# A change to a kernel

A Trainium2 kernel in Tile. Each change is traced through the code before it is run; then its result is given, and at the end why.

## The inputs

From the reference program:

~~~python
D_MODEL = 1024
BATCH = 1
SEQ = 512
DEPTH = 2
D_PLE = 256
HEAD_DIM = 64
N_HEADS_SGU = 4
N_HEADS_RET = 6
N_HEADS_FOX = 6
W_SGU = N_HEADS_SGU * HEAD_DIM
W_RET = N_HEADS_RET * HEAD_DIM
W_FOX = N_HEADS_FOX * HEAD_DIM
D_MIX = W_SGU + W_RET + W_FOX
CHUNK = 128
D_FF = 4 * D_MODEL
CONV_WIDTH = 3
ROPE_BASE = 10000.0
RMS_EPS = 1e-6
IN_SPLIT_SIZES = (W_SGU, W_SGU, W_RET, W_RET, W_RET, W_RET, W_FOX, W_FOX, W_FOX, N_HEADS_FOX)
N_IN = sum(IN_SPLIT_SIZES)
IN_SPLIT_POINTS = tuple(int(v) for v in np.cumsum(IN_SPLIT_SIZES)[:-1])
kernel_name = "hymba_style_sgu_retention_fox_block"
_drawn_inputs = setup_inputs
def setup_inputs(seed: int = 0) -> dict:
    key = jax.random.key(seed)
    ks = jax.random.split(key, 24)
    f32 = jnp.float32
    def nrm(k, shape, scale):
        return jax.random.normal(k, shape, f32) * scale
    def gain(k, shape):
        return 1.0 + 0.05 * jax.random.normal(k, shape, f32)
    return {
        "x": nrm(ks[0], (BATCH, SEQ, D_MODEL), 1.0),
        "p": nrm(ks[1], (DEPTH, BATCH, SEQ, D_PLE), 1.0),
        "positions": jnp.broadcast_to(jnp.arange(SEQ, dtype=jnp.int32)[None, :], (BATCH, SEQ)),
        "mix_pre_g": gain(ks[2], (DEPTH, D_MODEL)),
        "w_in": nrm(ks[3], (DEPTH, D_MODEL, N_IN), D_MODEL ** -0.5),
        "sgu_v_g": gain(ks[4], (DEPTH, N_HEADS_SGU, HEAD_DIM)),
        "sgu_w": nrm(ks[5], (DEPTH, N_HEADS_SGU, CHUNK, CHUNK), CHUNK ** -0.5),
        "sgu_b": 1.0 + 0.01 * jax.random.normal(ks[6], (DEPTH, N_HEADS_SGU, CHUNK), f32),
        "fox_b_f": 3.0 + 0.5 * jax.random.normal(ks[7], (DEPTH, N_HEADS_FOX), f32),
        "w_o": nrm(ks[8], (DEPTH, D_MIX, D_MODEL), D_MIX ** -0.5),
        "mix_post_g": gain(ks[9], (DEPTH, D_MODEL)),
        "ffn_pre_g": gain(ks[10], (DEPTH, D_MODEL)),
        "w_gate": nrm(ks[11], (DEPTH, D_MODEL, D_FF), D_MODEL ** -0.5),
        "w_up": nrm(ks[12], (DEPTH, D_MODEL, D_FF), D_MODEL ** -0.5),
        "conv_w": nrm(ks[13], (DEPTH, CONV_WIDTH, D_FF), CONV_WIDTH ** -0.5),
        "conv_b": nrm(ks[14], (DEPTH, D_FF), 0.01),
        "w_down": nrm(ks[15], (DEPTH, D_FF, D_MODEL), D_FF ** -0.5),
        "ffn_post_g": gain(ks[16], (DEPTH, D_MODEL)),
        "ple_pre_g": gain(ks[17], (DEPTH, D_MODEL)),
        "w_ple_gate": nrm(ks[18], (DEPTH, D_MODEL, D_MODEL), D_MODEL ** -0.5),
        "w_ple_proj": nrm(ks[19], (DEPTH, D_PLE, D_MODEL), D_PLE ** -0.5),
        "ple_post_g": gain(ks[20], (DEPTH, D_MODEL)),
    }
def setup_inputs(seed=0):
    import zlib
    import numpy as np
    out = dict(_drawn_inputs(seed))
    spreads = {}
    factors = {'sgu_v_g': 94.059, 'sgu_b': 200.0, 'conv_b': 8.0, 'ple_pre_g': 4.199, 'fox_b_f': 26.28}
    for name, (base, spread) in spreads.items():
        noise = np.random.default_rng([zlib.crc32(name.encode()), seed]).standard_normal(out[name].shape)
        drawn = base * np.exp(spread * noise) if base else spread * noise
        out[name] = __import__('jax').numpy.asarray(drawn.astype(out[name].dtype))
    for name, factor in factors.items():
        out[name] = (out[name] * factor).astype(out[name].dtype)
    return out
~~~

## The kernel

This version passes the check below. Lines that stand in the diff are not repeated here, as marked.

~~~python
from contextlib import ExitStack
import numpy as np
import concourse.bass as bass
import concourse.tile as tile
from concourse import mybir
F32 = mybir.dt.float32
F32R = mybir.dt.float32r
BF16 = mybir.dt.bfloat16
I32 = mybir.dt.int32
AF = mybir.ActivationFunctionType
ALU = mybir.AluOpType
AX = mybir.AxisListType
P = 128
D = 1024
S = 512
NCH = 4
DEPTH = 2
KB = 8
DFF = 4096
NIN = 3206
EPS = 1e-6
# ... lines 22 to 27 stand in the diff
    left = Decimal("6.28318530717958647692528676655900576839433879875021")
    parts = []
    for k in range(4):
        m, e = math.frexp(float(left))
        q = math.floor(m * 64) / 64 if k < 3 else m
        c = float(np.float32(math.ldexp(q, e)))
        parts.append(c)
        left -= Decimal(c)
    parts.append(float(np.float32(float(left))))
    return parts
def constants():
    idx = np.arange(P, dtype=np.float64)
    lg = np.log(1.0 - 2.0 ** (-5.0 - np.arange(6, dtype=np.float64)))
    diff = idx[None, :] - idx[:, None]
    decay = np.where(diff >= 0, np.exp(lg[:, None, None] * np.maximum(diff, 0.0)), 0.0) / 8.0
    qdec = np.exp(lg[:, None] * (idx + 1.0))
    kdec = np.exp(lg[:, None] * (P - 1.0 - idx)) / 8.0
    cd = np.exp(lg * P)
    hf = np.repeat(np.arange(2), 64)
    c = {}
    c["ident"] = np.eye(P)
    c["decay"] = decay.transpose(1, 0, 2).reshape(P, 6 * P)
    c["qdec"] = np.stack([qdec[2 * p + hf] for p in range(3)], 1).reshape(P, 3 * P)
    c["kdec"] = kdec.T
    c["cd"] = np.stack([cd[2 * p + hf] for p in range(3)], 1)
    c["invf"] = (10000.0 ** (-np.arange(32, dtype=np.float64) / 32))[np.arange(P) % 32][:, None]
    c["cum"] = np.concatenate([(idx[:, None] <= idx[None, :]).astype(np.float64), np.ones((P, 384))], 1)
    c["mask"] = np.where(idx[None, :] <= idx[:, None], 0.0, -1e30)
# ... lines 56 to 82 stand in the diff
    ident = const("ident")
    invf = const("invf")
    posi = wk("posi", dt=I32)
    G.dma_start(out=posi, in_=a["positions"][0:1, :].to_broadcast([P, S]))
    mask = wk("mask", (P, P))
    G.dma_start(out=mask, in_=a["c_mask"])
    decay = const("decay")
    qdec = const("qdec")
# ... lines 91 to 102 stand in the diff
        V.tensor_copy(ang, posi)
        V.tensor_scalar(out=ang, in0=ang, scalar1=invf[:, 0:1], scalar2=None, op0=ALU.mult)
        V.tensor_scalar(out=n, in0=ang, scalar1=float(1.0 / (2.0 * np.pi)), scalar2=ROUND, op0=ALU.mult, op1=ALU.add)
        V.tensor_scalar(out=n, in0=n, scalar1=-ROUND, scalar2=None, op0=ALU.add)
        for part in two_pi_parts():
            V.scalar_tensor_tensor(out=ang, in0=n, scalar=-part, in1=ang, op0=ALU.mult, op1=ALU.add)
        V.tensor_scalar(out=ang, in0=ang, scalar1=3.1415925, scalar2=-3.1415925, op0=ALU.min, op1=ALU.max)
        A.activation(sinT, ang, AF.Sin)
        V.scalar_tensor_tensor(out=n, in0=ang, scalar=-1.0, in1=ang, op0=ALU.mult, op1=ALU.max)
        V.tensor_scalar(out=n, in0=n, scalar1=-1.0, scalar2=float(np.pi / 2), op0=ALU.mult, op1=ALU.add)
        A.activation(cosT, n, AF.Sin)
    def rstd(parts, n, width=1, eng=None):
        e = eng or V
        vh = small("vh", width)
        if len(parts) == 2:
            e.tensor_tensor(out=vh, in0=parts[0], in1=parts[1], op=ALU.add)
            src = vh
        else:
            src = parts[0]
        e.tensor_scalar(out=vh, in0=src, scalar1=0.5 / n, scalar2=0.5 * EPS, op0=ALU.mult, op1=ALU.add)
        y = small("y", width)
        yi = y.bitcast(I32)
        e.tensor_scalar(out=yi, in0=vh.bitcast(I32), scalar1=1, scalar2=None, op0=ALU.logical_shift_right)
        e.tensor_scalar(out=yi, in0=yi, scalar1=-1, scalar2=MAGIC, op0=ALU.mult, op1=ALU.add)
        t = small("t", width)
        for _ in range(3):
            if width == 1:
                e.tensor_scalar(out=t, in0=y, scalar1=y[:, 0:1], scalar2=vh[:, 0:1], op0=ALU.mult, op1=ALU.mult)
                e.tensor_scalar(out=y, in0=t, scalar1=1.5, scalar2=y[:, 0:1], op0=ALU.subtract, op1=ALU.mult)
            else:
                e.tensor_tensor(out=t, in0=y, in1=y, op=ALU.mult)
                e.tensor_tensor(out=t, in0=t, in1=vh, op=ALU.mult)
# ... lines 135 to 146 stand in the diff
        r = rstd([ss], D)
        for hf in range(2):
            cs = slice(hf * 512, hf * 512 + 512)
            h = wk("h")
            V.scalar_tensor_tensor(out=h, in0=x[:, c, cs], scalar=r[:, 0:1], in1=g[:, cs], op0=ALU.mult, op1=ALU.mult)
            ps = bank("hps")
            for k in range(4):
                T.transpose(ps[:, k * P:(k + 1) * P], h[:, k * P:(k + 1) * P], ident)
            pv = ps.rearrange("p (k t) -> p k t", k=4)
            ks, ts = slice(hf * 4, hf * 4 + 4), slice(c * P, c * P + P)
            split(hT[:, 0, ks, ts], hT[:, 1, ks, ts], pv)
    def post_chunk(c, halves, g):
        ss, fg = [], []
        for hf, src in enumerate(halves):
            s1 = small("s1", 1)
            A.activation(junk()[:, 0:512], src, AF.Square, accum_out=s1)
            f = wk("fg")
            V.tensor_tensor(out=f, in0=src, in1=g[:, hf * 512:hf * 512 + 512], op=ALU.mult)
            ss.append(s1)
            fg.append(f)
        r = rstd(ss, D)
        for hf in range(2):
# ... lines 169 to 180 stand in the diff
            split(t[:, 0, :], t[:, 1, :], raw[:, hf * 512:hf * 512 + 512])
            ts.append(t)
        return lambda k, i: ts[k // 4][:, i, (k % 4) * P:(k % 4) * P + P]
    def tm_units(w, row, col, n, nk):
        units = []
        for k in range(0, nk, 2):
# ... lines 187 to 193 stand in the diff
                units.append(t)
        return units
    def mm3(ps, l_hi, l_lo, r_hi, r_lo, first, last):
        T.matmul(ps, lhsT=l_hi, rhs=r_hi, start=first, stop=False)
        T.matmul(ps, lhsT=l_hi, rhs=r_lo, start=False, stop=False)
        T.matmul(ps, lhsT=l_lo, rhs=r_hi, start=False, stop=last)
    def tm_mm(ps, act, k, c, u, n, first, last):
        ts = slice(c * P, c * P + P)
        mm3(ps[:, 0:n], act[:, 0, k, ts], act[:, 1, k, ts], u[:, 0, 0:n], u[:, 1, 0:n], first, last)
    def fm_mm(ps, act, w, t0, t1):
        for k in range(KB):
            mm3(ps[:, t0:t1], w(k, 0), w(k, 1), act[:, 0, k, t0:t1], act[:, 1, k, t0:t1], k == 0, k == KB - 1)
    def tm_chunk_major(act, units, n, done):
        nk = len(units)
        for c in range(NCH):
            ps = bank()
            for k in range(nk):
                tm_mm(ps, act, k, c, units[k], n, k == 0, k == nk - 1)
            done(c, ps)
    def to_concat(cc, blk, o):
        ps = bank("cps")
        for c in range(NCH):
            T.transpose(ps[:, c * P:(c + 1) * P], o[:, c * P:(c + 1) * P], ident)
# ... lines 217 to 238 stand in the diff
        ps = bank("sbps")
# ... lines 240 to 246 stand in the diff
        def uv_done(c, ps):
            A.activation(au[:, c, :], ps[:, 0:256], AF.Gelu_apprx_tanh)
            A.activation(av[:, c, :], ps[:, 256:512], AF.Gelu_apprx_tanh)
        tm_chunk_major(hT, tm_units(w_in, 0, C_U, 512, KB), 512, uv_done)
        tm_chunk_major(hT, tm_units(w_in, 0, C_RV, 384, KB), 384, lambda c, ps: V.tensor_copy(rv[:, c, :], ps[:, 0:384]))
        ss = small("ss16", 16, bufs=2)
        for hf in range(2):
            sq = wk("sq")
            src = a16[:, 1536 + hf * 512:1536 + hf * 512 + 512]
            A.activation(sq, src, AF.Square)
            V.tensor_reduce(out=ss[:, hf * 8:hf * 8 + 8], in_=sq.rearrange("p (g d) -> p g d", d=64), axis=AX.X, op=ALU.add)
        r16 = rstd([ss], 64, 16)
        for c in range(NCH):
            v3 = av[:, c, :].rearrange("p (h d) -> p h d", h=4)
            V.tensor_tensor(out=v3, in0=v3, in1=r16[:, c * 4:c * 4 + 4].unsqueeze(2).to_broadcast([P, 4, 64]), op=ALU.mult)
            V.tensor_tensor(out=av[:, c, :], in0=av[:, c, :], in1=gv, op=ALU.mult)
        oa = [wk("oa") for _ in range(2)]
        for c2 in range(2):
            ps = bank("sps")
            pv = ps.rearrange("p (c h d) -> p c h d", c=2, h=4)
            for c in range(2):
                for h in range(4):
                    T.matmul(pv[:, c, h, :], lhsT=wT[:, h * P:(h + 1) * P], rhs=av[:, c2 * 2 + c, h * 64:h * 64 + 64], start=True, stop=True)
            for h in range(4):
                ov = oa[h // 2].rearrange("p (c s d) -> p c s d", c=NCH, s=2)
                V.scalar_tensor_tensor(
                    out=ov[:, c2 * 2:c2 * 2 + 2, h % 2, :], in0=pv[:, :, h, :], scalar=bT[:, h:h + 1],
                    in1=au[:, c2 * 2:c2 * 2 + 2, h * 64:h * 64 + 64], op0=ALU.add, op1=ALU.mult)
        for b in range(2):
            to_concat(cc, b, oa[b])
        tm_chunk_major(hT, tm_units(w_in, 0, C_RG, 384, KB), 384, lambda c, ps: A.activation(sg[:, c, :], ps[:, 0:384], AF.Silu))
        lf = small("lf", 24)
        lfv = lf.rearrange("p (c h) -> p c h", c=NCH)
        def fv_done(c, ps):
            A.copy(fv[:, c, :], ps[:, 0:384])
            V.tensor_tensor(out=lfv[:, c, :], in0=ps[:, 384:390], in1=fb, op=ALU.add)
        tm_chunk_major(hT, tm_units(w_in, 0, C_FV, 390, KB), 390, fv_done)
        e, z, z2, q = (small(n, 24) for n in ("e", "z", "z2", "q"))
        V.scalar_tensor_tensor(out=e, in0=lf, scalar=-1.0, in1=lf, op0=ALU.mult, op1=ALU.max)
        A.activation(e, e, AF.Exp, scale=-1.0)
        V.tensor_scalar(out=z, in0=e, scalar1=2.0, scalar2=None, op0=ALU.add)
        V.reciprocal(z, z)
        V.tensor_tensor(out=z, in0=z, in1=e, op=ALU.mult)
        V.tensor_tensor(out=z2, in0=z, in1=z, op=ALU.mult)
        V.tensor_scalar(out=q, in0=z2, scalar1=1.0 / 17, scalar2=None, op0=ALU.mult)
        for d in (15, 13, 11, 9, 7, 5, 3):
            V.scalar_tensor_tensor(out=q, in0=q, scalar=1.0 / d, in1=z2, op0=ALU.add, op1=ALU.mult)
        V.scalar_tensor_tensor(out=q, in0=q, scalar=1.0, in1=z, op0=ALU.add, op1=ALU.mult)
        V.tensor_scalar(out=lf, in0=lf, scalar1=0.0, scalar2=None, op0=ALU.min)
        V.scalar_tensor_tensor(out=lf, in0=q, scalar=-2.0, in1=lf, op0=ALU.mult, op1=ALU.add)
        if dbg:
            dbg(f"lf{l}", lf)
        ps = bank("cumps")
        for c in range(NCH):
            T.matmul(ps[0:6, c * P:512], lhsT=lfv[:, c, :], rhs=cum[:, 0:512 - c * P], start=c == 0, stop=c == NCH - 1)
        A.copy(cst[:, 0, :], ps[0:6, :])
        V.memset(cst[:, 1, :], 1.0)
        A.mul(cst[:, 2, :], ps[0:6, :], -1.0)
        def fox_proj(p):
            tiles = []
            for i, c0 in enumerate((C_FQ, C_FK)):
                w = fm_unit(w_in, c0 + p * P)
                ps = bank("fps")
                fm_mm(ps, hT, w, 0, S)
                for s in range(2):
                    t = wk("fq" if i == 0 else "fk")
                    if i == 0:
                        A.mul(t[0:64, :], ps[s * 64:s * 64 + 64, :], 0.125)
                    else:
                        A.copy(t[0:64, :], ps[s * 64:s * 64 + 64, :])
                    h = 2 * p + s
                    G.dma_start(out=t[64:66, :], in_=cst[h:h + 1, i:i + 2, :])
                    tiles.append(t)
            return tiles
        def fox_attend(p, tiles):
            o = wk("fo")
            ov = o.rearrange("p (c s d) -> p c s d", c=NCH, s=2)
            for s in range(2):
                h = 2 * p + s
                q, k = tiles[s], tiles[2 + s]
                nm, den = small("nm", 4), small("den", 4)
                ops = bank("ops")
                for c in range(NCH):
                    n = (c + 1) * P
                    ps = bank("sps")
                    T.matmul(ps[:, 0:n], lhsT=q[0:66, c * P:n], rhs=k[0:66, 0:n], start=True, stop=False)
                    T.matmul(ps[:, c * P:n], lhsT=ident_b, rhs=mask_b, start=False, stop=True)
                    V.tensor_reduce(out=nm[:, c:c + 1], in_=ps[:, 0:n], axis=AX.X, op=ALU.max, negate=True)
                    e = wk("pe")
                    A.activation(e[:, 0:n], ps[:, 0:n], AF.Exp, bias=nm[:, c:c + 1], accum_out=den[:, c:c + 1])
                    tp = bank("tps")
                    for j in range(c + 1):
                        T.transpose(tp[:, j * P:(j + 1) * P], e[:, j * P:(j + 1) * P], ident)
                    et = wk("pt")
                    (A.copy if c % 2 else V.tensor_copy)(et[:, 0:n], tp[:, 0:n])
                    for j in range(c + 1):
                        T.matmul(ops[:, c * 64:c * 64 + 64], lhsT=et[:, j * P:(j + 1) * P], rhs=fv[:, j, h * 64:h * 64 + 64], start=j == 0, stop=j == c)
                V.reciprocal(den, den)
                V.tensor_tensor(out=ov[:, :, s, :], in0=ops[:, 0:256].rearrange("p (c d) -> p c d", c=NCH), in1=den.unsqueeze(2).to_broadcast([P, NCH, 64]), op=ALU.mult)
            to_concat(cc, 5 + p, o)
        def ret_proj(p):
            res = []
            for c0 in (C_RQ, C_RK):
                w = fm_unit(w_in, c0 + p * P)
                ps = bank("rps")
                fm_mm(ps, hT, w, 0, S)
                r, m = wk("rr"), wk("rm")
                for s in (0, 64):
                    A.mul(r[s:s + 32, :], ps[s + 32:s + 64, :], -1.0)
                    A.copy(r[s + 32:s + 64, :], ps[s:s + 32, :])
                V.tensor_tensor(out=m, in0=ps, in1=cosT, op=ALU.mult)
                V.tensor_tensor(out=r, in0=r, in1=sinT, op=ALU.mult)
                V.tensor_tensor(out=m, in0=m, in1=r, op=ALU.add)
                res.append(m)
            return res
        def ret_core(p, q, k):
            inn = []
            for s in range(2):
                fs = slice(s * 64, s * 64 + 64)
                ps = bank("ips")
                for c in range(NCH):
                    T.matmul(ps[:, c * P:(c + 1) * P], lhsT=k[fs, c * P:(c + 1) * P], rhs=q[fs, c * P:(c + 1) * P], start=True, stop=True)
                t = wk("inn")
                h = 2 * p + s
                V.tensor_tensor(out=t.rearrange("p (c t) -> p c t", c=NCH), in0=ps.rearrange("p (c t) -> p c t", c=NCH),
                                in1=decay[:, h * P:(h + 1) * P].unsqueeze(1).to_broadcast([P, NCH, P]), op=ALU.mult)
                inn.append(t)
            ps = bank("kps")
            for c in range(NCH - 1):
                T.transpose(ps[:, c * P:(c + 1) * P], k[:, c * P:(c + 1) * P], ident)
            kt = wk("kt")
            for s in range(2):
                h = 2 * p + s
                kv = kt[:, 0:384].rearrange("p (c s d) -> p c s d", c=3, s=2)[:, :, s, :]
                V.tensor_scalar(out=kv, in0=ps[:, 0:384].rearrange("p (c s d) -> p c s d", c=3, s=2)[:, :, s, :], scalar1=kdec[:, h:h + 1], scalar2=None, op0=ALU.mult)
            qd = wk("qd")
            V.tensor_tensor(out=qd.rearrange("p (c t) -> p c t", c=NCH), in0=q.rearrange("p (c t) -> p c t", c=NCH),
                            in1=qdec[:, p * P:(p + 1) * P].unsqueeze(1).to_broadcast([P, NCH, P]), op=ALU.mult)
            kvp = bank("kvps")
            for c in range(NCH - 1):
                for s in range(2):
                    h = 2 * p + s
                    T.matmul(kvp[s * 64:s * 64 + 64, c * 64:c * 64 + 64], lhsT=kt[:, c * P + s * 64:c * P + s * 64 + 64], rhs=rv[:, c, h * 64:h * 64 + 64], start=True, stop=True)
            R = wk("R")
            V.tensor_copy(R[:, 0:64], kvp[:, 0:64])
            for c in (1, 2):
                V.scalar_tensor_tensor(out=R[:, c * 64:c * 64 + 64], in0=R[:, c * 64 - 64:c * 64], scalar=cd[:, p:p + 1], in1=kvp[:, c * 64:c * 64 + 64], op0=ALU.mult, op1=ALU.add)
            ops = [bank("rops") for _ in range(2)]
            for c in range(NCH):
                for s in range(2):
                    h = 2 * p + s
                    fs = slice(s * 64, s * 64 + 64)
                    dst = ops[s][:, c * 64:c * 64 + 64]
                    T.matmul(dst, lhsT=inn[s][:, c * P:(c + 1) * P], rhs=rv[:, c, h * 64:h * 64 + 64], start=True, stop=c == 0)
                    if c:
                        T.matmul(dst, lhsT=qd[fs, c * P:(c + 1) * P], rhs=R[fs, c * 64 - 64:c * 64], start=False, stop=True)
            sq = wk("rsq")
            for s in range(2):
                A.activation(sq[:, s * 256:s * 256 + 256], ops[s][:, 0:256], AF.Square)
            ss = small("ss8", 8, bufs=2)
            V.tensor_reduce(out=ss, in_=sq.rearrange("p (g d) -> p g d", d=64), axis=AX.X, op=ALU.add)
            r8 = rstd([ss], 64, 8)
            o = wk("ro")
            ov = o.rearrange("p (c s d) -> p c s d", c=NCH, s=2)
            sv = sg[:, :, p * P:(p + 1) * P].rearrange("p c (s d) -> p c s d", s=2)
            for s in range(2):
                V.tensor_tensor(out=ov[:, :, s, :], in0=ops[s][:, 0:256].rearrange("p (c d) -> p c d", c=NCH), in1=r8[:, s * 4:s * 4 + 4].unsqueeze(2).to_broadcast([P, NCH, 64]), op=ALU.mult)
            V.tensor_tensor(out=ov, in0=ov, in1=sv, op=ALU.mult)
            to_concat(cc, 2 + p, o)
        f0 = fox_proj(0)
        r0 = ret_proj(0)
        fox_attend(0, f0)
        f1 = fox_proj(1)
        ret_core(0, *r0)
        fox_attend(1, f1)
        r1 = ret_proj(1)
        f2 = fox_proj(2)
        ret_core(1, *r1)
        fox_attend(2, f2)
        r2 = ret_proj(2)
        ret_core(2, *r2)
        if dbg:
            dbg(f"cc{l}", cc.bitcast(F32))
        return cc
    def out_proj(l, cc, g, nxt):
        w = a["w_o"][l]
        order = (0, 1, 5, 6, 7, 2, 3, 4)
# ... lines 434 to 440 stand in the diff
                tm_mm(first[c], cc, k, c, u, 512, i == 0, i == KB - 1)
        def done(c, ps):
            post_chunk(c, (first[c], ps), g)
            nxt(c)
        tm_chunk_major(cc, tm_units(w, 0, 512, 512, KB), 512, done)
    def ffn(l, hT, g, nxt):
        cpar = wk("cpar")
        G.dma_start(out=cpar[0:96, 0:P], in_=a["conv_w"][l].rearrange("j (b f) -> (j b) f", f=P))
# ... lines 449 to 459 stand in the diff
                A.activation(cv, gps, AF.Identity, bias=cw[:, 3, B:B + 1], scale=cw[:, 2, B:B + 1])
                V.scalar_tensor_tensor(out=cv[:, 1:S], in0=gps[:, 0:S - 1], scalar=cw[:, 1, B:B + 1], in1=cv[:, 1:S], op0=ALU.mult, op1=ALU.add)
                V.scalar_tensor_tensor(out=cv[:, 2:S], in0=gps[:, 0:S - 2], scalar=cw[:, 0, B:B + 1], in1=cv[:, 2:S], op0=ALU.mult, op1=ALU.add)
                A.activation(cv, cv, AF.Gelu_apprx_tanh)
                V.tensor_tensor(out=cv, in0=cv, in1=ups, op=ALU.mult)
                split(act[:, 0, b, :], act[:, 1, b, :], cv)
            b = 0
            if q == 0:
                ws = []
                for b in range(2):
                    ws.append(fm_unit(a["w_gate"][l], b * P))
                    ws.append(fm_unit(a["w_up"][l], b * P))
                pss = [bank("gu") for _ in range(4)]
                for t0 in (0, 256):
                    for w, ps in zip(ws, pss):
                        fm_mm(ps, hT, w, t0, t0 + 256)
                finish(0, pss[0], pss[1])
                finish(1, pss[2], pss[3])
                b = 2
            while b < KB:
                col = (q * KB + b) * P
                w = fm_unit(a["w_gate"][l], col)
                gps = bank("gps")
                fm_mm(gps, hT, w, 0, S)
                w = fm_unit(a["w_up"][l], col)
                ups = bank("ups")
                fm_mm(ups, hT, w, 0, S)
                finish(b, gps, ups)
                b += 1
            wd = a["w_down"][l]
            for hf in range(2):
                cs = slice(hf * 512, hf * 512 + 512)
                if q == 3 and hf == 1:
                    def done(c, ps):
                        V.tensor_tensor(out=facc[:, c, 512:1024], in0=ps, in1=facc[:, c, 512:1024], op=ALU.add)
                        post_chunk(c, (facc[:, c, 0:512], facc[:, c, 512:1024]), g)
                        nxt(c)
                    tm_chunk_major(act, tm_units(wd, q * 1024, 512, 512, KB), 512, done)
                    continue
                units = tm_units(wd, q * 1024, hf * 512, 512, KB)
                banks = [bank("dn") for _ in range(NCH)]
                for k in range(KB):
                    for c in range(NCH):
                        tm_mm(banks[c], act, k, c, units[k], 512, k == 0, k == KB - 1)
                for c in range(NCH):
                    if q == 0:
                        A.copy(facc[:, c, cs], banks[c])
                    else:
                        V.tensor_tensor(out=facc[:, c, cs], in0=banks[c], in1=facc[:, c, cs], op=ALU.add)
    def ple_embed(l):
        pT = [wk("pT", (P, 512), F32R) for _ in range(4)]
        for c2 in range(2):
            pr = wk("pr")
            prv = pr.rearrange("p (c n) -> p c n", c=2)
            G.dma_start(out=prv, in_=a["p"][l, 0, c2 * 256:c2 * 256 + 256, :].rearrange("(c p) n -> p c n", p=P))
            for k in range(2):
                ps = bank("pps")
                for c in range(2):
# ... lines 518 to 524 stand in the diff
                ps = bank("eps")
                ts = slice(c * P, c * P + P)
                for k in range(2):
                    mm3(ps, pT[2 * k][:, ts], pT[2 * k + 1][:, ts], units[k][:, 0, :], units[k][:, 1, :], k == 0, k == 1)
                A.copy(e[:, c, hf * 512:hf * 512 + 512], ps)
        return e
    def ple(l, hT, e, g, nxt):
        w = a["w_ple_gate"][l]
        sums = {}
        for hf in range(2):
            cs = slice(hf * 512, hf * 512 + 512)
            def done(c, ps):
                sgm = wk("sgm")
                A.activation(sgm, ps, AF.Sigmoid)
                V.tensor_tensor(out=e[:, c, cs], in0=e[:, c, cs], in1=sgm, op=ALU.mult)
                if hf:
                    post_chunk(c, (e[:, c, 0:512], e[:, c, 512:1024]), g)
                    nxt(c)
            tm_chunk_major(hT, tm_units(w, 0, hf * 512, 512, KB), 512, done)
    ov = out[0].rearrange("(c p) d -> p c d", p=P)
    hT = new_hT()
    for c in range(NCH):
        norm_chunk(c, g_first, hT)
    rotary_tables()
    for l in range(DEPTH):
        cc = mixers(l, hT)
        g_post, g_pre = gain("mix_post_g", l), gain("ffn_pre_g", l)
        hT = new_hT()
        out_proj(l, cc, g_post, lambda c: norm_chunk(c, g_pre, hT))
        if dbg:
            dbg(f"x1_{l}", x)
        g_post, g_pre2 = gain("ffn_post_g", l), gain("ple_pre_g", l)
        hT2 = None
        holder = {}
        def after_ffn(c):
            if "h" not in holder:
                holder["h"] = new_hT()
            norm_chunk(c, g_pre2, holder["h"])
        ffn(l, hT, g_post, after_ffn)
        if dbg:
            dbg(f"x2_{l}", x)
        e = ple_embed(l)
        g_post = gain("ple_post_g", l)
        if l + 1 < DEPTH:
            g_pre3 = gain("mix_pre_g", l + 1)
            nh = {}
            def after_ple(c):
                if "h" not in nh:
                    nh["h"] = new_hT()
                norm_chunk(c, g_pre3, nh["h"])
# ... lines 575 to 581 stand in the diff
def kernel(**inputs):
    import concourse.bacc as _bacc
    from concourse.bass_utils import run_bass_kernel_spmd as _run
    nc = _bacc.Bacc("TRN2", target_bir_lowering=False, num_devices=1)
    arrays, aps = {}, {}
    given = {n: np.ascontiguousarray(inputs[n]) for n in _INS}
    given.update({"c_" + n: v for n, v in constants().items()})
    for n, v in given.items():
# ... lines 590 to 596 stand in the diff
    return r.results[0]["out_0_dram"]
~~~

## The check

Each version is built for the chip and then run in the instruction-level simulator with its race detector on. The run must end, and the outputs must be finite and agree with the reference within bounds. A version can fail by a data race, a semaphore race, a deadlock, NaN or inf, wrong values, a read of memory that it has not written, or a refusal by the build. The simulator fills memory that was never written with NaN and refuses most reads of bytes that still belong to an earlier tile. Tile gives a tile its slot at its first write; tiles of one tag take their slots in the order in which the code first writes them, while other ready work may be reordered; a deadlock over slots is found when the kernel is built.

## Change 1, to the kernel above

~~~diff
--- before.py
+++ after.py
@@ -22,6 +22,212 @@
 C_U, C_V, C_RQ, C_RK, C_RV, C_RG, C_FQ, C_FK, C_FV, C_FF = 0, 256, 512, 896, 1280, 1664, 2048, 2432, 2816, 3200
 MAGIC = 0x5F3759DF - (1 << 22) - (1 << 31)
 ROUND = 12582912.0
+class Plan:
+    HOP = 90
+    RATE = {"PE": 2.4, "ACT": 1.4, "DVE": 0.96, "POOL": 0.5}
+    FIXED = {"PE": 4, "ACT": 160, "DVE": 68, "POOL": 100, "SP": 60}
+    def __init__(self):
+        self.ops = []
+        self.tiles = {}
+        self.offset = 0
+    def pool(self, pool):
+        plan = self
+        def tile_(shape, dt, tag, name, bufs):
+            t = pool.tile(shape, dt, tag=tag, name=name, bufs=bufs)
+            plan.tiles[t.tensor.name] = [tag, bufs, [], 0]
+            return t
+        return tile_
+    def engine(self, name, eng):
+        plan = self
+        class Engine:
+            def __getattr__(self, method):
+                def record(*args, **kw):
+                    plan.record(name, getattr(eng, method), method, args, kw)
+                return record
+        return Engine()
+    @staticmethod
+    def region(ap):
+        dims = [tuple(d) for d in ap.ap]
+        step, parts = dims[0]
+        p0, f0 = divmod(ap.offset, step) if step else (0, ap.offset)
+        runs = [(f0, f0 + 1)]
+        for st, n in reversed(dims[1:]):
+            if st == 0 or n == 1:
+                continue
+            lo, hi = runs[0]
+            if len(runs) == 1 and st <= hi - lo:
+                runs = [(lo, hi + st * (n - 1))]
+            else:
+                runs = [(a + i * st, b + i * st) for i in range(n) for a, b in runs]
+        return p0, p0 + parts, runs
+    @staticmethod
+    def overlap(a, b):
+        if a[0] >= b[1] or b[0] >= a[1]:
+            return False
+        return any(x0 < y1 and y0 < x1 for x0, x1 in a[2] for y0, y1 in b[2])
+    def record(self, engine, fn, method, args, kw):
+        i = len(self.ops)
+        outs, ins = [], []
+        first = True
+        for k, v in [(None, v) for v in args] + list(kw.items()):
+            if not isinstance(v, bass.AP):
+                continue
+            is_out = k in ("out", "accum_out") or (k is None and first)
+            if k is None:
+                first = False
+            (outs if is_out else ins).append(v)
+        deps, news, used = set(), [], []
+        for aps, write in ((ins, False), (outs, True)):
+            for ap in aps:
+                name = ap.tensor.name
+                if name not in self.tiles:
+                    continue
+                t = self.tiles[name]
+                used.append(name)
+                if not t[2]:
+                    news.append(name)
+                r = self.region(ap)
+                for j, w, q in t[2]:
+                    if (write or w) and j != i and j not in deps and self.overlap(r, q):
+                        deps.add(j)
+                t[2].append((i, write, r))
+        self.ops.append((engine, fn, args, kw, deps, news, used, self.cost(engine, method, outs, ins, kw), i + self.offset))
+    def cost(self, engine, method, outs, ins, kw):
+        if "dma" in method:
+            n = 4.0
+            for d in outs[0].shape:
+                n *= d
+            return self.FIXED["SP"], n
+        n = 1
+        for d in outs[0].shape[1:]:
+            n *= d
+        if method in ("tensor_reduce",):
+            n = 1
+            for d in ins[0].shape[1:]:
+                n *= d
+        c = self.FIXED[engine]
+        if engine == "PE":
+            if method == "transpose":
+                return 108, 0
+            dt = kw["lhsT"].dtype
+            if dt == F32R:
+                return max(n, 256) / 2.4 + 2, 0
+            return n * (4 if dt == F32 else 1) / 2.4 + 4, 0
+        rate = self.RATE[engine]
+        if method == "reciprocal":
+            rate /= 8
+        if engine == "DVE" and method in ("tensor_copy",) and bass.MemoryType.PSUM not in str(ins[0].space):
+            rate *= 2
+        return c + n / rate, 0
+    def issue(self):
+        import heapq
+        ops = self.ops
+        n = len(ops)
+        left = [0] * n
+        users = [[] for _ in range(n)]
+        for i, o in enumerate(ops):
+            left[i] = len(o[4])
+            for j in o[4]:
+                users[j].append(i)
+        uses = {}
+        for o in ops:
+            for t in set(o[6]):
+                uses[t] = uses.get(t, 0) + 1
+        fifo, slots = {}, {}
+        for o in ops:
+            for t in o[5]:
+                tag, bufs = self.tiles[t][0], self.tiles[t][1]
+                fifo.setdefault(tag, []).append(t)
+                slots.setdefault(tag, [0] * bufs)
+        head = {tag: 0 for tag in fifo}
+        ready_at = [0.0] * n
+        names = ("PE", "ACT", "DVE", "POOL", "SP")
+        free = {e: 0.0 for e in names}
+        waiting = {e: [] for e in names}
+        ready = {e: [] for e in names}
+        done_at = [0.0] * n
+        dma_free = 0.0
+        order = []
+        parked = {}
+        finish = []
+        def offer(i, now):
+            o = ops[i]
+            at = ready_at[i]
+            for t in o[5]:
+                tag = self.tiles[t][0]
+                if fifo[tag][head[tag]] != t:
+                    parked.setdefault(tag, []).append(i)
+                    return
+                if not slots[tag]:
+                    parked.setdefault(tag, []).append(i)
+                    return
+            for t in o[5]:
+                tag = self.tiles[t][0]
+                at = max(at, heapq.heappop(slots[tag]))
+                head[tag] += 1
+            heapq.heappush(waiting[o[0]], (max(at, now), o[8], i))
+            for t in o[5]:
+                unpark(self.tiles[t][0], now)
+        def unpark(tag, now):
+            for k in sorted(parked.pop(tag, [])):
+                offer(k, now)
+        def complete(i, now):
+            for t in set(ops[i][6]):
+                uses[t] -= 1
+                if not uses[t]:
+                    tag = self.tiles[t][0]
+                    heapq.heappush(slots[tag], now)
+                    unpark(tag, now)
+            for j in users[i]:
+                if ops[i][0] != "PE" or ops[j][0] != "PE":
+                    release(j, now)
+        def release(j, now):
+            left[j] -= 1
+            ready_at[j] = max(ready_at[j], now)
+            if not left[j]:
+                offer(j, now)
+        for i in range(n):
+            if not left[i]:
+                offer(i, 0.0)
+        now = 0.0
+        while len(order) < n:
+            progress = False
+            for e in names:
+                while waiting[e] and waiting[e][0][0] <= now:
+                    _, pr, i = heapq.heappop(waiting[e])
+                    heapq.heappush(ready[e], (pr, i))
+                if ready[e] and free[e] <= now:
+                    _, i = heapq.heappop(ready[e])
+                    busy, nbytes = ops[i][7]
+                    free[e] = now + busy
+                    end = now + busy + self.HOP
+                    if nbytes:
+                        dma_free = max(dma_free, now + 700) + nbytes / 330.0
+                        end = dma_free + 1400
+                    order.append(i)
+                    heapq.heappush(finish, (end, i))
+                    if e == "PE":
+                        for j in users[i]:
+                            if ops[j][0] == "PE":
+                                release(j, now + busy)
+                    progress = True
+            if progress:
+                continue
+            nxt = [finish[0][0]] if finish else []
+            for e in names:
+                if ready[e]:
+                    nxt.append(free[e])
+                elif waiting[e]:
+                    nxt.append(max(free[e], waiting[e][0][0]))
+            t = min(x for x in nxt)
+            now = max(now, t)
+            while finish and finish[0][0] <= now:
+                _, i = heapq.heappop(finish)
+                complete(i, now)
+        self.span = now
+        for i in order:
+            o = ops[i]
+            o[1](*o[2], **o[3])
 def two_pi_parts():
     import math
     from decimal import Decimal
@@ -56,27 +262,30 @@
     return {k: np.ascontiguousarray(v.astype(np.float32)) for k, v in c.items()}
 def body(ctx, tc, a, out, dbg=None):
     nc = tc.nc
-    V, A, G, T = nc.vector, nc.scalar, nc.gpsimd, nc.tensor
+    plan = Plan()
+    V, A, G, T, SY = (plan.engine(n, e) for n, e in (
+        ("DVE", nc.vector), ("ACT", nc.scalar), ("POOL", nc.gpsimd), ("PE", nc.tensor), ("SP", nc.sync)))
     cp = ctx.enter_context(tc.tile_pool(name="cp", bufs=1))
     wp = ctx.enter_context(tc.tile_pool(name="wp", bufs=1))
     pp = ctx.enter_context(tc.tile_pool(name="pp", bufs=8, space=bass.MemoryType.PSUM))
+    cpt, wpt, ppt = plan.pool(cp), plan.pool(wp), plan.pool(pp)
     def bank(name="ps"):
-        return pp.tile([P, 512], F32, tag="ps", name=name)
+        return ppt([P, 512], F32, tag="ps", name=name, bufs=8)
     def wk(name, shape=(P, 512), dt=F32):
-        return wp.tile(list(shape), dt, tag="wk", name=name, bufs=11)
+        return wpt(list(shape), dt, tag="wk", name=name, bufs=11)
     def small(name, n, dt=F32, bufs=4):
-        return wp.tile([P, n], dt, tag=f"{name}_{n}", name=name, bufs=bufs)
+        return wpt([P, n], dt, tag=f"{name}_{n}", name=name, bufs=bufs)
     def const(name, q=G):
         ap = a["c_" + name]
-        t = cp.tile(list(ap.shape), F32, name="k_" + name)
+        t = cpt(list(ap.shape), F32, tag="k_" + name, name="k_" + name, bufs=1)
         q.dma_start(out=t, in_=ap)
         return t
-    x = cp.tile([P, NCH, D], F32, name="x")
+    x = cpt([P, NCH, D], F32, tag="x", name="x", bufs=1)
     xv = a["x"][0].rearrange("(c p) d -> p c d", p=P)
     for c in range(NCH):
-        nc.sync.dma_start(out=x[:, c, :], in_=xv[:, c, :])
+        SY.dma_start(out=x[:, c, :], in_=xv[:, c, :])
     def gain(name, l):
-        t = wp.tile([P, D], F32, tag="gbc", name=f"{name}{l}", bufs=2)
+        t = wpt([P, D], F32, tag="gbc", name=f"{name}{l}", bufs=2)
         G.dma_start(out=t, in_=a[name][l:l + 1, :].to_broadcast([P, D]))
         return t
     g_first = gain("mix_pre_g", 0)
@@ -91,12 +300,12 @@
     kdec = const("kdec")
     cd = const("cd")
     cum = const("cum")
-    ident_b = cp.tile([P, P], BF16, name="ident_b")
-    mask_b = cp.tile([P, P], BF16, name="mask_b")
+    ident_b = cpt([P, P], BF16, tag="ident_b", name="ident_b", bufs=1)
+    mask_b = cpt([P, P], BF16, tag="mask_b", name="mask_b", bufs=1)
     V.tensor_copy(ident_b, ident)
     V.tensor_copy(mask_b, mask)
-    sinT = cp.tile([P, S], F32, name="sinT")
-    cosT = cp.tile([P, S], F32, name="cosT")
+    sinT = cpt([P, S], F32, tag="sinT", name="sinT", bufs=1)
+    cosT = cpt([P, S], F32, tag="cosT", name="cosT", bufs=1)
     def rotary_tables():
         ang = wk("ang")
         n = wk("angn")
@@ -135,12 +344,12 @@
                 e.scalar_tensor_tensor(out=y, in0=t, scalar=1.5, in1=y, op0=ALU.subtract, op1=ALU.mult)
         return y
     def junk():
-        return wp.tile([P, D], BF16, tag="junk", name="junk", bufs=1)
+        return wpt([P, D], BF16, tag="junk", name="junk", bufs=1)
     def split(dst_hi, dst_lo, src):
         A.copy(dst_hi, src)
         V.tensor_tensor(out=dst_lo, in0=src, in1=dst_hi.bitcast(F32), op=ALU.subtract)
     def new_hT():
-        return wp.tile([P, 2, KB, S], F32R, tag="hT", name="hT")
+        return wpt([P, 2, KB, S], F32R, tag="hT", name="hT", bufs=1)
     def norm_chunk(c, g, hT):
         ss = small("ss", 1)
         A.activation(junk(), x[:, c, :], AF.Square, accum_out=ss)
@@ -169,12 +378,12 @@
             cs = slice(hf * 512, hf * 512 + 512)
             V.scalar_tensor_tensor(out=x[:, c, cs], in0=fg[hf], scalar=r[:, 0:1], in1=x[:, c, cs], op0=ALU.mult, op1=ALU.add)
     def raw_tile():
-        return wp.tile([P, 1024], F32, tag="raw", name="raw", bufs=3)
+        return wpt([P, 1024], F32, tag="raw", name="raw", bufs=3)
     def whl_tile():
-        return wp.tile([P, 2, 512], F32R, tag="whl", name="whl", bufs=8)
+        return wpt([P, 2, 512], F32R, tag="whl", name="whl", bufs=8)
     def fm_unit(w, col):
         raw = raw_tile()
-        nc.sync.dma_start(out=raw.rearrange("p (k n) -> p k n", k=KB), in_=w[:, col:col + P].rearrange("(k p) n -> p k n", p=P))
+        SY.dma_start(out=raw.rearrange("p (k n) -> p k n", k=KB), in_=w[:, col:col + P].rearrange("(k p) n -> p k n", p=P))
         ts = []
         for hf in range(2):
             t = whl_tile()
@@ -187,7 +396,7 @@
             raw = raw_tile()
             rv = raw.rearrange("p (k n) -> p k n", k=2)
             r0 = row + k * P
-            nc.sync.dma_start(out=rv[:, :, 0:n], in_=w[r0:r0 + 2 * P, col:col + n].rearrange("(k p) n -> p k n", p=P))
+            SY.dma_start(out=rv[:, :, 0:n], in_=w[r0:r0 + 2 * P, col:col + n].rearrange("(k p) n -> p k n", p=P))
             for j in range(2):
                 t = whl_tile()
                 split(t[:, 0, 0:n], t[:, 1, 0:n], rv[:, j, 0:n])
@@ -217,22 +426,22 @@
         split(cc[:, 0, blk, :], cc[:, 1, blk, :], ps)
     def mixers(l, hT):
         w_in = a["w_in"][l]
-        big = wp.tile([P, 4096], F32, tag="big", name="mixb")
-        a16 = wp.tile([P, 4096], F32, tag="a16", name="mixa")
+        big = wpt([P, 4096], F32, tag="big", name="mixb", bufs=1)
+        a16 = wpt([P, 4096], F32, tag="a16", name="mixa", bufs=1)
         rv = big[:, 0:1536].rearrange("p (c n) -> p c n", c=NCH)
         sg = big[:, 1536:3072].rearrange("p (c n) -> p c n", c=NCH)
         au = big[:, 3072:4096].rearrange("p (c n) -> p c n", c=NCH)
         fv = a16[:, 0:1536].rearrange("p (c n) -> p c n", c=NCH)
         av = a16[:, 1536:2560].rearrange("p (c n) -> p c n", c=NCH)
         cst = a16[0:6, 2560:4096].rearrange("p (r t) -> p r t", r=3)
-        cc = wp.tile([P, 2, KB, S], F32R, tag="act", name="cc")
+        cc = wpt([P, 2, KB, S], F32R, tag="act", name="cc", bufs=1)
         wn = wk("sguw")
         G.dma_start(out=wn.rearrange("p (h s) -> p h s", h=4), in_=a["sgu_w"][l].rearrange("h t s -> t h s"))
         G.affine_select(out=wn, in_=wn, pattern=[[0, 4], [-1, P]], compare_op=ALU.is_ge, fill=0.0, base=0, channel_multiplier=1)
         ps = bank("wtps")
         for h in range(4):
             T.transpose(ps[:, h * P:(h + 1) * P], wn[:, h * P:(h + 1) * P], ident)
-        wT = wp.tile([P, 512], F32, tag="wT", name="wT")
+        wT = wpt([P, 512], F32, tag="wT", name="wT", bufs=1)
         A.copy(wT, ps)
         sb = wk("sgub", (P, P))
         G.dma_start(out=sb[0:4, :], in_=a["sgu_b"][l])
@@ -240,7 +449,7 @@
         T.transpose(ps[:, 0:4], sb[0:4, :], ident[0:4, 0:4])
         bT = small("bT", 4, bufs=2)
         V.tensor_copy(bT, ps[:, 0:4])
-        gv = wp.tile([P, 256], F32, tag="gv", name="gv")
+        gv = wpt([P, 256], F32, tag="gv", name="gv", bufs=1)
         G.dma_start(out=gv, in_=a["sgu_v_g"][l].rearrange("h d -> (h d)").unsqueeze(0).to_broadcast([P, 256]))
         fb = small("fb", 6, bufs=2)
         G.dma_start(out=fb, in_=a["fox_b_f"][l:l + 1, :].to_broadcast([P, 6]))
@@ -434,7 +643,7 @@
         first = [bank("wo0") for _ in range(NCH)]
         for i, k in enumerate(order):
             raw = raw_tile()
-            nc.sync.dma_start(out=raw[:, 0:512], in_=w[k * P:(k + 1) * P, 0:512])
+            SY.dma_start(out=raw[:, 0:512], in_=w[k * P:(k + 1) * P, 0:512])
             u = whl_tile()
             split(u[:, 0, :], u[:, 1, :], raw[:, 0:512])
             for c in range(NCH):
@@ -449,11 +658,11 @@
         G.dma_start(out=cpar[96:128, 0:P], in_=a["conv_b"][l].rearrange("(b f) -> b f", f=P))
         ps = bank("cpps")
         T.transpose(ps[:, 0:P], cpar[:, 0:P], ident)
-        cw = wp.tile([P, 4, 32], F32, tag="cw", name="cw")
+        cw = wpt([P, 4, 32], F32, tag="cw", name="cw", bufs=1)
         V.tensor_copy(cw, ps[:, 0:P].rearrange("p (j b) -> p j b", j=4))
-        facc = wp.tile([P, NCH, D], F32, tag="big", name="facc")
+        facc = wpt([P, NCH, D], F32, tag="big", name="facc", bufs=1)
         for q in range(4):
-            act = wp.tile([P, 2, KB, S], F32R, tag="act", name="act")
+            act = wpt([P, 2, KB, S], F32R, tag="act", name="act", bufs=1)
             def finish(b, gps, ups):
                 B = q * KB + b
                 cv = wk("cv")
@@ -518,7 +727,7 @@
                     T.transpose(ps[:, c * P:(c + 1) * P], prv[:, c, k * P:(k + 1) * P], ident)
                 ts = slice(c2 * 256, c2 * 256 + 256)
                 split(pT[2 * k][:, ts], pT[2 * k + 1][:, ts], ps[:, 0:256])
-        e = wp.tile([P, NCH, D], F32, tag="a16", name="e")
+        e = wpt([P, NCH, D], F32, tag="a16", name="e", bufs=1)
         for hf in range(2):
             units = tm_units(a["w_ple_proj"][l], 0, hf * 512, 512, 2)
             for c in range(NCH):
@@ -575,7 +784,8 @@
             ple(l, holder["h"], e, g_post, after_ple)
             hT = nh["h"]
         else:
-            ple(l, holder["h"], e, g_post, lambda c: nc.sync.dma_start(out=ov[:, c, :], in_=x[:, c, :]))
+            ple(l, holder["h"], e, g_post, lambda c: SY.dma_start(out=ov[:, c, :], in_=x[:, c, :]))
+    plan.issue()
 _INS = ["x", "p", "positions", "mix_pre_g", "w_in", "sgu_v_g", "sgu_w", "sgu_b", "fox_b_f", "w_o", "mix_post_g",
         "ffn_pre_g", "w_gate", "w_up", "conv_w", "conv_b", "w_down", "ffn_post_g", "ple_pre_g", "w_ple_gate",
         "w_ple_proj", "ple_post_g"]
@@ -590,7 +800,7 @@
         arrays[f"in_{n}_dram"] = v
         aps[n] = nc.dram_tensor(f"in_{n}_dram", v.shape, mybir.dt.from_np(v.dtype), kind="ExternalInput").ap()
     out = nc.dram_tensor("out_0_dram", (1, S, D), F32, kind="ExternalOutput").ap()
-    with tile.TileContext(nc) as tc:
+    with tile.TileContext(nc, linearize=True) as tc:
         with ExitStack() as ctx:
             body(ctx, tc, aps, out)
     r = _run(nc, [arrays], core_ids=[0])
~~~

### Trace

1. The hunks, in order.
- Hunk 1 adds `class Plan`. `record` stores each call with its dependencies, `news` and `used`. `issue` simulates five engines and then makes the real calls in the simulated order.
- Hunk 2 wraps the engines and sends pool calls through `plan.pool`. Tags stay "ps" 8, "wk" 11 and small 4, and each constant gets a tag with one slot.
- Hunks 3 and 4 wrap `ident_b`, `mask_b`, `sinT`, `cosT`, "junk" and "hT" (one slot).
- Hunks 5 and 6 wrap "raw" 3 and "whl" 8, and move weight DMAs to `SY`.
- Hunks 7 and 8 wrap "big", "a16", "act", "wT" and "gv", one slot each.
- Hunks 9 to 11 wrap the `w_o` load, "cw", `facc`, `act` and `e`.
- Hunk 12 wraps the output DMA and adds `plan.issue()`.
- Hunk 13 sets `linearize=True`.

2. Are operands classed rightly? `is_out = k in ("out", "accum_out") or (k is None and first)`. `T.matmul(ps, lhsT=..., rhs=...)` gives `ps` as output. `A.activation(junk(), x[:, c, :], AF.Square, accum_out=ss)` gives two outputs. `V.reciprocal(z, z)` gives one output and one input. Pointer `bias`, `scale` and `scalar1` are keywords and become inputs. This closes.

3. Is `region` right? For `t[64:66, :]` of a [128,512] tile, the offset is 64*512 and the step 512, so p0=64, two partitions, run (0,512). For `t[0:64, :]` it is 0..64, run (0,512). `overlap` tests `a[0] >= b[1]`, and 64 >= 64 is true, so it returns False. That is correct as bytes go. The bitcasts shown keep four-byte elements, so counts agree.

4. Do dependencies between operations hold? Reads are compared with writes, and writes with everything, through `(write or w)`. A PE pair is released at `now + busy`; any other pair is released by `complete`. `left` counts both kinds once. Overlapping accesses keep their order.

5. Is every write to a tile held until that tile has a slot? The slot is taken only in `offer`, through `for t in o[5]`, and `o[5]` is `news`, filled by `if not t[2]: news.append(name)`. Only the first recorded access of a tile carries the gate. A second write to a disjoint region has neither `news` nor an overlap with the first. Nothing in `offer` then holds it. The question is whether such a write can overtake its tile's gated one.

6. The sharpest case is in `fox_proj`:
`A.mul(t[0:64, :], ps[s * 64:s * 64 + 64, :], 0.125)` is recorded first and carries `news`. Then comes
`G.dma_start(out=t[64:66, :], in_=cst[h:h + 1, i:i + 2, :])`.
By step 3 the DMA does not overlap the copy. Its only dependencies are the writers of `cst`: `A.copy(cst[:, 0, :], ...)`, `V.memset(cst[:, 1, :], 1.0)` and `A.mul(cst[:, 2, :], ...)`. It does not depend on the projection, on `ps`, or on the reservation of `t`.

7. By hand for layer 0. The calls `fox_proj(0)`, `fox_proj(1)` and `fox_proj(2)` each record 2 x 2 = 4 such DMAs, so 12 tiles of tag "wk".
- i=0 reads rows 0 and 1 of `cst`. Those 6 DMAs are released when the copy and the memset complete.
- i=1 reads rows 1 and 2. The other 6 are released when `A.mul` completes, at its end plus `HOP`.
- In `issue` each is pushed into `waiting["POOL"]`, and POOL takes 60 ns per DMA by `self.FIXED["SP"], n`. All twelve leave in roughly 0.7 ns x 1000 after the last release.

8. Could a tile of `fox_proj(0)` be finished before the twelfth DMA leaves? The last reads of its `q` and `k` are the score matmuls with `lhsT=q[0:66, ...]` and `rhs=k[0:66, ...]`, which overlap partitions 64 and 65 and so depend on the DMA. Its modelled end is `dma_free + 1400`, at least 2100 ns after it leaves. The i=1 tiles are released only with `A.mul`, so all six stay unread for over 2 us more, past the 720 ns in which the rest leave. Each i=0 tile is read together with an i=1 tile of the same `p` and `s`. No matmul that reads any of the twelve can precede the twelfth DMA.

9. The real calls therefore place first writes to 12 "wk" tiles before any last use among them, against `bufs=11`. The plan's own `slots["wk"]` never sees this, since these operations hold no `news`. The emitted code gives Tile a real first write at each DMA (or at the copy, where that went earlier).

10. Can Tile escape by reordering? Under `linearize=True`, by its name, the order stands, and the twelfth write waits for a release that comes after it. Without that reading, first writes of a tag still keep code order. `fox_attend(0)` needs "wk" tiles `fo`, `pe` and `pt`, whose first writes come after the twelve. The `pe` write, `A.activation(e[:, 0:n], ...)`, depends on matmuls reading the twelve, so it must be behind them. The first tiles to be released could only be a `q`/`k` pair of p=0, whose c=3 scores read `k[0:66, 0:n]`. Those scores fill banks without needing "wk", but all eleven slots are taken by tiles in DMA order, six of them i=0 tiles first. The 12th tile is an i=1 tile of p=2. So the linear order closes the cycle.

11. A second place is independent of that. In `ple` at hf=1, `nxt(0)` runs `norm_chunk` into a new "hT" (one slot) while chunks 1 to 3 still read the old one. The first `A.copy` of `split(hT[:, 0, ks, ts], ...)` for hf=0 parks. The hf=1 copy writes `ks` 4..8, is disjoint and ungated. The modelled post and norm chain is near 10 us, while the three remaining chunks take 3 x 24 x 215 ns = 15.5 us on PE. The new hT is written in the order before the old one's last reads, with one slot.

12. PSUM groups. In `ret_core`, `T.matmul(dst, ..., start=True, stop=c == 0)` for c=2 is disjoint from c=1, so it may go before the c=1 matmul with `rhs=R[...]`, `start=False`, which waits on the `R` chain. The Trainium skill's PSUM page says a `first_mm` clears the written bits of the whole bank on the quadrants written, so the late matmul would overwrite instead of adding. On a chip this is a likely wrong value, but it needs a kernel that has been built.

13. Does the plan itself stall? The gated operations follow record order, and where `hT` parks, the bank tag needs at most 6 `hps` plus one `ps`, 7 of 8. `issue` should reach its final loop.

14. Ranking. The slot cycle of steps 7 to 10, backed by step 11, is met while the kernel is built. The lost accumulation of step 12 could be seen only in a run. The forecast is a deadlock over slots found at the build.

Verdict before the run: it deadlocks (chance of passing: 4 in 100).

### Result

The version deadlocked.

~~~text
DeadlockException: Deadlock detected!
Tile mixa_1208 (needed by I-2277, InstMemset from kernel.py::230) is waiting for a slot of tag 'a16' of pool 'wp' (bufs=1); all of that tag's slots are held by mixa_119.
If the tiles on a line above must be live at the same time, raise bufs= for their tag or give some of them another tag.
  line 803, in kernel: with tile.TileContext(nc, linearize=True) as tc:
~~~

## Trying a fix

Step 5 found it: the layer 1 `V.memset(cst[:, 1, :], 1.0)` is I-2277, ungated and without dependencies on mixa_1208, while mixa_119 holds the one 'a16' slot. The repair makes every access follow the tile's first. Step 12's slip is mended too: TensorE writes to one tile keep recorded order.

~~~diff
--- before.py
+++ after.py
@@ -89,5 +89,6 @@
                 r = self.region(ap)
                 for j, w, q in t[2]:
-                    if (write or w) and j != i and j not in deps and self.overlap(r, q):
+                    if (write or w) and j != i and j not in deps and (
+                            j == t[2][0][0] or (engine == "PE" and self.ops[j][0] == "PE") or self.overlap(r, q)):
                         deps.add(j)
                 t[2].append((i, write, r))
~~~

Each tile's first recorded access is a write and holds the slot gate, so no other access can now be emitted before it. Last uses complete before a reused slot is granted. The new edges all point backwards in recorded order and add no cycle. In `ple`, six `hps` banks plus one `ps` fit the eight. The main risk is a further fault, in values or in the build's treatment of the linear order, that the deadlock hid. Chance of passing: 82 in 100.

The patched version passed the check.

The build and the run pass, so the slot gate holds; the patched version was not run on a chip. The patch cures the fault for the check, but adds more order than needed: disjoint writes wait in the plan for the tile's first access to finish, not only for its slot, and transposes that accumulate nothing are chained. The TensorE clause was not tested alone, so neither its need nor its effect is proven.

## Why change 1 failed

The deciding rule: in a fixed order of calls, a tile's first real write must come after the last use of the tile whose slot it takes. A gate kept by the first recorded access holds only if that access is also issued first. The loop `if not left[i]: offer(i, 0.0)` breaks this for an access with empty `deps`. Before the change the calls were made in code order, with the memset behind layer 0's uses.

On a chip. The build stops while the instructions are being ordered, so no program exists and nothing reaches a chip.

The trace in hindsight. Step 5 decided it: the gate sits on the first recorded access, and a disjoint later write escapes. Step 6 then called the `cst` DMAs "The sharpest case". False: those wait for the writers of `cst`, whereas the memset in `mixers` waits for nothing, is offered at time 0, and has a tag with one slot.

The cycle of steps 7 to 10 and step 11's `hT` order are not what the message shows, and no run isolates them; in the patched version the first-access edge holds both kinds of write back. Step 10's reading of `linearize` rested on its name. Step 13 is borne out: `issue` reached its real calls. Step 12's hazard follows from the printed dependencies, since disjoint matmuls of one bank had no edge. The patched version orders them, but no run showed wrong values without that edge.

To carry over. When a kernel reorders its own calls by a home-made plan, check that whichever access of a tile is issued first reserves the slot. Look first for writes with no inputs, such as a memset of a disjoint region.
